# A change to a kernel

A Trainium2 kernel in Tile for eight cores. Each change is traced through the code before it is run; then its result is given, and at the end why.

## The inputs

From the reference program:

~~~python
D_MODEL = 1024
BATCH = 1
SEQ = 1024
DEPTH = 1
GRID_W = 64
CTX_LEN = 256
EPS = 1e-6
RG_WIDTH = D_MODEL
RG_BLOCKS = 16
RG_BLOCK = RG_WIDTH // RG_BLOCKS
RG_C = 8.0
CONV_W = 4
CONV_PAD_LEFT = 2
ML_WIDTH = D_MODEL
ML_HEADS = 4
ML_HEAD_DIM = ML_WIDTH // ML_HEADS
ML_QKV_BLOCK = 4
ML_CHUNK = 64
N_IN = 2 * RG_WIDTH + 2 * ML_WIDTH + 2 * D_MODEL
D_FF = int(math.ceil(8 * D_MODEL / 3 / 256)) * 256
kernel_name = "hybrid_rglru_mlstm_dit_block"
~~~

The reference program's inputs, by name, type and shape, before any split over the cores:

~~~text
x: bfloat16 [1, 1024, 1024]
c: bfloat16 [1, 1024]
ctx: bfloat16 [1, 256, 1024]
c_ctx: bfloat16 [1024]
w_mod: bfloat16 [1, 1024, 6144]
b_mod: bfloat16 [1, 6144]
norm1_g: bfloat16 [1, 1024]
norm2_g: bfloat16 [1, 1024]
w_in: bfloat16 [1, 1024, 6144]
rg_conv_w: bfloat16 [1, 4, 1024]
rg_conv_b: bfloat16 [1, 1024]
rg_wa: bfloat16 [1, 2, 16, 64, 64]
rg_ba: bfloat16 [1, 2, 1024]
rg_wx: bfloat16 [1, 2, 16, 64, 64]
rg_bx: bfloat16 [1, 2, 1024]
rg_lambda: bfloat16 [1, 2, 1024]
ml_conv_w: bfloat16 [1, 4, 1024]
ml_conv_b: bfloat16 [1, 1024]
ml_wq: bfloat16 [1, 256, 4, 4]
ml_wk: bfloat16 [1, 256, 4, 4]
ml_wv: bfloat16 [1, 256, 4, 4]
ml_wi: bfloat16 [1, 2, 3072, 4]
ml_bi: bfloat16 [1, 2, 4]
ml_wf: bfloat16 [1, 2, 3072, 4]
ml_bf: bfloat16 [1, 2, 4]
ml_norm_g: bfloat16 [1, 1024]
ml_skip: bfloat16 [1, 1024]
w_branch_rg: bfloat16 [1, 1024, 1024]
w_branch_ml: bfloat16 [1, 1024, 1024]
w_out: bfloat16 [1, 1024, 1024]
w_ffn_in: bfloat16 [1, 1024, 5632]
w_ffn_out: bfloat16 [1, 2816, 1024]
final_norm_g: bfloat16 [1024]
~~~

## The kernel

This version passes the check below. Parts that the changes do not touch are left out, as marked.

~~~python
from contextlib import ExitStack
import ml_dtypes
import numpy as np
import concourse.bass as bass
import concourse.tile as tile
from concourse import mybir
BF = mybir.dt.bfloat16
F32 = mybir.dt.float32
FR = mybir.dt.float32r
AF = mybir.ActivationFunctionType
ALU = mybir.AluOpType
AX = mybir.AxisListType
# ... lines 13 to 18 left out
NJ = 11
# ... lines 20 to 44 left out
        before = p[:, None] < p[None, :]
# ... lines 46 to 56 left out
def kernel(tc, ins, outs):
    nc = tc.nc
    V, S, P, T, Y = nc.vector, nc.scalar, nc.gpsimd, nc.tensor, nc.sync
    pid = nc.partition_id()
    d = pid % 2
    par = (pid // 2) * 2 + (1 - d)
# ... lines 63 to 68 left out
    with es:
        ps = es.enter_context(tc.psum_pool(name="ps", bufs=8))
        K = es.enter_context(tc.sbuf_pool(name="keep", bufs=1))
        es.enter_context(tc.manual_schedule(engines={ET.PE, ET.Activation, ET.DVE, ET.Pool}))
        A = es.enter_context(tc.sbuf_pool(name="arena", bufs=1))
        def bank(dt=F32, shape=None):
            return ps.tile(shape or [128, 512], dt, name="bank", tag="bank")
        def at(kb, shape, dt, name, bufs=None):
            return A.tile(shape, dt, name=name, offset=int(kb * 1024), bufs=bufs)
        def exchange(dst, src, stream, **pat):
            with tc.collective(replica_groups=GROUP, shared_outs=[dst], sems=1, stream=stream) as cc:
                (r,) = cc.sems
                inc = cc.remote_dma_broadcast_einops(dst, src, remote_sem=r, **pat)
                cc.wait_inc(r, inc, acquire=[dst])
        hp = pid // 2
        cst = K.tile([128, 288], BF, name="cst")
        S.dma_start(out=cst[:], in_=t_cs[:, :])
# ... lines 86 to 89 left out
        V.memset(va2[:], 0.0)
        vb = K.tile([128, 128], BF, name="vb")
        V.memset(vb[:], 0.0)
        rgw = at(41, [128, 2, 2, 128], BF, "rgw")
# ... lines 94 to 100 stand in the diff
        S.dma_start(out=va[0:8, :], in_=ins["c"][0].rearrange("(k p) -> k p", p=128))
        S.dma_start(out=va[8:16, :], in_=ins["c_ctx"][:].rearrange("(k p) -> k p", p=128))
        dum = K.tile([128, 1], F32, name="dum")
        S.activation(dum[:], epsf[:], AF.Silu)
# ... lines 105 to 112 stand in the diff
        Y.dma_start(out=va[16:18, :], in_=ins["b_mod"][0, bass.ds(pid * 256, 256)].rearrange("(k p) -> k p", p=128))
        Y.dma_start(out=va[18:26, :], in_=ins["norm1_g"][0].rearrange("(k p) -> k p", p=128))
        xa = at(0, [128, 10, 1024], BF, "xa")
        win = ins["w_in"][0].rearrange("(k p) n -> p k n", p=128)
        w1 = at(28, [128, 8, 256], BF, "w1")
        identf = K.tile([128, 128], F32, name="identf")
        for s in range(10):
            if s == 2:
                Y.dma_start(out=identf[:], in_=t_ci[:, :])
            if s == 4:
                Y.dma_start(out=w1[:], in_=win[:, :, bass.ds(hp * 256 + 2048, 256)])
            Y.dma_start(out=xa[:, s, :], in_=xv[8 * s : 8 * s + 8, :, :] if s < 8 else ins["ctx"][0, 128 * (s - 8) : 128 * (s - 7), :])
        w1r = at(156.25, [128, 8, 128], BF, "w1r")
        Y.dma_start(out=w1r[:], in_=win[:, :, bass.ds(pid * 128, 128)])
        Y.dma_start(out=vb[19:21, :], in_=ins["rg_lambda"][0])
        for b in range(2):
            Y.dma_start(out=vb[4 + 4 * b : 8 + 4 * b, :], in_=ins["ml_conv_w"][0, :, bass.ds(hp * 256 + b * 128, 128)])
        Y.dma_start(out=vb[13:15, :], in_=ins["ml_conv_b"][0, bass.ds(hp * 256, 256)].rearrange("(b n) -> b n", b=2))
        Y.dma_start(out=vb[0:4, :], in_=ins["rg_conv_w"][0])
        Y.dma_start(out=vb[12:13, :], in_=ins["rg_conv_b"][:, :])
        Y.dma_start(out=vb[15:17, :], in_=ins["rg_ba"][0])
        Y.dma_start(out=vb[17:19, :], in_=ins["rg_bx"][0])
        Y.dma_start(out=vb[21:22, :], in_=ins["ml_norm_g"][:, :])
        Y.dma_start(out=vb[22:23, :], in_=ins["ml_skip"][:, :])
        w4 = K.tile([128, 3, 2, 4], BF, name="w4")
        for q, nm in enumerate(("ml_wq", "ml_wk", "ml_wv")):
            Y.dma_start(out=w4[:, q], in_=ins[nm][0, bass.ds(hp * 64, 64)].rearrange("(b n) i o -> (n i) b o", b=2))
        wgt = K.tile([128, 2, 2, 3, 2, 4], BF, name="wgt")
        for g, nm in enumerate(("ml_wi", "ml_wf")):
            for q in range(2):
                for b in range(2):
                    Y.dma_start(
                        out=wgt[:, g, q, :, b],
                        in_=ins[nm][0, q].rearrange("(q r) h -> r q h", q=3)[bass.ds(hp * 256 + 128 * b, 128)],
                    )
        for g, nm in enumerate(("rg_wa", "rg_wx")):
            for b in range(2):
                Y.dma_start(
                    out=rgw[b * 64 : b * 64 + 64, :, g, b * 64 : b * 64 + 64],
                    in_=ins[nm][0, :, b].rearrange("d i o -> i d o"),
                )
        gbias = K.tile([128, 2], BF, name="gbias")
        Y.dma_start(out=gbias[:, 0:1], in_=ins["ml_bi"][0, 0, :].partition_broadcast(128))
        Y.dma_start(out=gbias[:, 1:2], in_=ins["ml_bf"][0, 0, :].partition_broadcast(128))
        dcf = at(44, [128, 366], F32, "dcf")
        Y.dma_start(out=dcf[:], in_=t_cf[bass.ds(d * 128, 128), :])
        dcb = at(46, [128, 1024], BF, "dcb")
        Y.dma_start(out=dcb[:], in_=t_cb[bass.ds(d * 128, 128), :])
# ... lines 161 to 171 stand in the diff
        P.memset(z8[:], 0.0)
        for t in (ub[:, 0], ub[:, 1], rb[:]):
            P.tensor_copy(t[:, 0:2], z8[:, 0:2])
            P.tensor_copy(t[:, 1026:1029], z8[:, 0:3])
            P.tensor_copy(t[:, 1285:1288], z8[:, 0:3])
        pv = bank(BF, [128, 128])
        T.transpose(pv[:], va[:], identb)
        junk = at(173.25, [128, 1024], BF, "junk")
        V.scalar_tensor_tensor(junk[:], x_t[:], 1.0, x_t[:], op0=ALU.mult, op1=ALU.mult, accum_out=ss[:, 0:1])
        vA = K.tile([128, 128], F32, name="vA")
# ... lines 182 to 192 stand in the diff
            for j in range(nj):
                for k in range(8):
                    T.matmul(pm[:, 2 * j : 2 * j + 2], wt[:, k, j * 128 : (j + 1) * 128], sil[:, k, :], start=(k == 0), stop=(k == 7))
            V.tensor_tensor(
                dst.rearrange("p (j c) -> p j c", c=2),
                pm[:, 0 : 2 * nj].rearrange("p (j c) -> p j c", c=2),
                vA[:, brow : brow + nj].unsqueeze(2).to_broadcast([128, nj, 2]),
                op=ALU.add,
            )
        gat32 = at(48, [128, 8, 1280], FR, "gat32")
        gat = at(88, [128, 8, 1280], BF, "gat")
        def xtile(s):
            pt = bank(BF, [128, 8, 128])
            for k in range(8):
# ... lines 207 to 214 stand in the diff
        V.tensor_copy(mvt[:], mall[:, :, 0:4])
        mv = mvt[:].rearrange("p r (i c) -> p (r i) c", c=2)
        g1n, g2n, gfn = vA[:, 18:26], vA[:, 36:44], vA[:, 44:52]
        s1 = K.tile([128, 8, 2], F32, name="s1")
        for c in range(2):
            V.scalar_tensor_tensor(s1[:, :, c], mv[:, 8:16, c], 1.0, g1n, op0=ALU.add, op1=ALU.mult)
        shb = K.tile([128, 8, 2], BF, name="shb")
# ... lines 222 to 242 stand in the diff
                T.matmul(pb[:, 2 * b : 2 * b + 2], w1[:, k, b * 128 : b * 128 + 128], shb[:, k, :], start=(k == 0), stop=(k == 7))
        bias = K.tile([128, 3, 2], F32, name="bias")
# ... lines 245 to 252 stand in the diff
            V.tensor_tensor(t[:, 0:n], o[:, 0:n], rsb[:, 512 * hh : 512 * hh + n], op=ALU.mult)
            return t[:, 0:n]
        def proj(b, hh):
            n = 256 if hh == 2 else 512
            o = bank()
            for k in range(8):
                w = wl[:, k, b * 128 : b * 128 + 128] if hh < 2 else wc[:, k, b * 128 : b * 128 + 128] if b < 2 else wcr[:, k, :]
                T.matmul(o[:, 0:n], w, gat32[:, k, 512 * hh : 512 * hh + n], start=(k == 0), stop=(k == 7))
            t = evac(o, hh)
            bi = bias[:, b, (1 if hh == 2 else 0) : (2 if hh == 2 else 1)]
            if hh == 2:
                dst = ub[:, b, 1029:1285] if b < 2 else rb[:, 1029:1285]
                S.activation(dst, t, AF.Identity, bias=bi)
            elif b < 2:
                S.activation(ub[:, b, 2 + 512 * hh : 2 + 512 * hh + 512], t, AF.Identity, bias=bi)
            else:
# ... lines 269 to 299 stand in the diff
            for b in range(2):
                V.tensor_tensor(
                    bdn[:, q, b],
                    w4[:, q, b, :].unsqueeze(1).to_broadcast([128, 32, 4]),
                    bmask.unsqueeze(2).to_broadcast([128, 32, 4]),
# ... lines 305 to 319 stand in the diff
            if len(sent) > 1:
                tc.add_manual_dep(
                    t.ins, sent[-2].ins.name, mybir.DependencyInfo(mybir.DependencyClass.Sync, mybir.DependencyReason.DATA), reason="at most two bulk pieces in flight"
                )
            sent.append(t)
        def mat(kb, nm, name):
            t = at(kb, [128, 8, 1024], BF, name)
            for h in range(4):
                bulk(t[:, 2 * h : 2 * h + 2], ins[nm][0].rearrange("(k p) n -> p k n", p=128)[:, 2 * h : 2 * h + 2])
            return t
        fsrc = ins["w_ffn_in"][0].rearrange("(k p) n -> p k n", p=128)
# ... lines 331 to 339 left out
        def ffn_out(j):
            n = 4 if j < 5 else 2
            t = at(gofs[j], [128, n, 1024], BF, f"wfo{j}")
            for a in range(0, n, 2):
                r0 = 512 * j + 128 * a
                bulk(t[:, a : a + 2, :], ins["w_ffn_out"][0, r0 : r0 + 256, :].rearrange("(a p) n -> p a n", p=128))
# ... lines 346 to 348 left out
        def conv(buf, i, seg):
            o = bank()
            base, n = (1027, 256) if seg == 2 else (512 * seg, 512)
            for j in range(4):
# ... lines 353 to 398 stand in the diff
                u0 = 1029 + 128 * c if c < 2 else 2 + 128 * (c - 2)
                for b in range(2):
# ... lines 401 to 450 stand in the diff
        ta = [big[:, 4, :], big[:, 5, :]]
        aa = [big[:, 6, :], big[:, 7, :]]
        hdd = ta
        def rg_tanh(dd):
            for g in range(2):
                for p0, n in ((0, 256), (256, 512), (768, 512)):
                    o = bank()
                    T.matmul(o[:, 0:n], rgw[:, dd, g, :], xrb[:, p0 : p0 + n], start=True, stop=True)
                    S.activation((thr, thi)[g][dd][:, p0 : p0 + n], o[:, 0:n], AF.Tanh, scale=0.5, bias=hb[:, 2 * g + dd : 2 * g + dd + 1])
        qt = at(161.25, [128, 2, 1024], FR, "qt")
        vx = at(173.25, [128, 10, 257], BF, "vx")
        P.memset(vx[:, :, 256:257], 1.0)
        xs = at(130.5, [128, 1024], BF, "xs")
        P.tensor_scalar(xs[:], xcb[:].rearrange("p b t -> p (b t)")[:, bass.ds(d * 1280 + 256, 1024)], ngh[:, 1:2], None, op0=ALU.mult)
        kw = at(178.4375, [128, 10, 256], BF, "kw")
        def do_qt(b, hh):
            o = bank()
            T.matmul(o[:], mqk[:, b, :], xc[:, b, 256 + 512 * hh : 768 + 512 * hh], start=True, stop=True)
            V.tensor_copy(qt[:, b, 512 * hh : 512 * hh + 512], o[:])
        def do_vx(cc):
            o = bank()
            for c2 in range(2):
                c = 2 * cc + c2
                u0 = 1029 + 128 * c if c < 2 else 2 + 128 * (c - 2)
                for b in range(2):
                    T.matmul(o[:, c2 * 256 + b * 128 : c2 * 256 + b * 128 + 128], ub[:, b, u0 : u0 + 128], bdv[:, b, :], start=True, stop=True)
            V.tensor_copy(vx[:, 2 * cc : 2 * cc + 2, 0:256], o[:].rearrange("p (c n) -> p c n", c=2))
            o = bank(BF, [128, 2, 2, 128])
            for c2 in range(2):
                c = 2 * cc + c2
# ... lines 481 to 490 stand in the diff
            o = bank()
            for k in range(8):
                T.matmul(o[:], w2s[:, k, b, :], gat[:, k, 512 * hh : 512 * hh + 512], start=(k == 0), stop=(k == 7))
            S.activation(
                bun[:, 4 * hh : 4 * hh + 4, SLOT[b], :],
                o[:].rearrange("p (s t) -> p s t", s=4),
                AF.Tanh if b else AF.Gelu_apprx_tanh,
# ... lines 498 to 508 stand in the diff
        fx = K.tile([128, 10], F32, name="fx")
# ... lines 510 to 543 stand in the diff
            o = bank()
            T.matmul(o[:, 0 : n * 128], identb, dcb[:, 0 : n * 128], start=True, stop=False)
            for c in range(g0, g1):
                T.matmul(
# ... lines 548 to 555 stand in the diff
        V.tensor_tensor(mx[:], pbm, Mend[:].unsqueeze(1).to_broadcast([128, 10, 10]), op=ALU.add)
        Mp = K.tile([128, 10], F32, name="Mp")
        V.tensor_reduce(Mp[:], mx[:], axis=AX.X, op=ALU.max)
# ... lines 559 to 565 left out
        D = K.tile([128, 4, 10], F32, name="D")
        V.tensor_tensor(D[:, 1], Gc[:], Mi[:], op=ALU.subtract)
        V.tensor_tensor(D[:, 0], Mp[:], Mt[:], op=ALU.subtract)
# ... lines 569 to 576 stand in the diff
        PT = W
        for hh in range(2):
            o = bank()
            T.matmul(o[:], identb, dcb[:, 512:1024], start=True, stop=False)
            for n in range(4):
                c = 2 + 4 * hh + n
                T.matmul(o[:, n * 128 : (n + 1) * 128], nMt[:, c : c + 1].to_broadcast([128, 128]), identf[:], start=False, stop=(n == 3))
            for n in range(4):
                c = 2 + 4 * hh + n
                S.activation(W[:, 4 * hh + n, :], o[:, n * 128 : (n + 1) * 128], AF.Exp, bias=Gc[:, c : c + 1])
            sc = bank()
            for n in range(4):
                c = 4 * hh + n
                for b in range(2):
                    T.matmul(
                        sc[:, n * 128 : (n + 1) * 128],
                        xc[:, b, 256 + c * 128 : 256 + (c + 1) * 128],
# ... lines 594 to 598 left out
            o = bank()
            for n in range(4):
                T.matmul(o[:, n * 128 : (n + 1) * 128], D[:, 0, 2 + 4 * hh + n : 3 + 4 * hh + n].to_broadcast([128, 128]), identf[:], start=True, stop=True)
# ... lines 602 to 608 stand in the diff
        vxf = vx[:].rearrange("p c n -> p (c n)")
        PTf = PT[:].rearrange("p c n -> p (c n)")
        def rg2(dd):
            V.scalar_tensor_tensor(thr[dd], thr[dd], 1.0, ta[dd], op0=ALU.add, op1=ALU.mult)
            S.activation(ta[dd], thr[dd], AF.Sqrt, scale=0.25)
            P.tensor_tensor(thi[dd], thi[dd], ta[dd], op=ALU.mult)
        def rg3(dd):
            hd, a_, b_ = hdd[dd], aa[dd], thi[dd]
            if dd == 0:
                V.tensor_tensor_scan(hd, a_, b_, 0.0, op0=ALU.mult, op1=ALU.add)
            else:
# ... lines 620 to 631 stand in the diff
            Cp, Cn = Cs[(i + 1) % 2], Cs[i % 2]
            if i < 9:
                for b in range(2):
                    o = bank()
                    T.matmul(o[:, 0:257], kwf[:, bass.ds(n * 256 + b * 128, 128)], vxf[:, bass.ds(n * 257, 257)], start=True, stop=True)
                    if i == 0:
                        V.tensor_copy(Cn[:, b, :], o[:, 0:257])
                    else:
                        V.scalar_tensor_tensor(Cn[:, b, :], Cp[:, b, :], D[:, 3, bass.ds(n, 1)], o[:, 0:257], op0=ALU.mult, op1=ALU.add)
            if i >= 2:
                m = n - 2
                oi = bank()
                T.matmul(oi[:, 0:257], PTf[:, bass.ds(m * 128, 128)], vxf[:, bass.ds(n * 257, 257)], start=True, stop=False)
                for b in range(2):
                    T.matmul(oi[:, 0:257], qtb[:, b, bass.ds(m * 128, 128)], Cp[:, b, :], start=False, stop=(b == 1))
                dn = K.tile([128, 1], F32, name="dn", bufs=2)
                V.scalar_tensor_tensor(dn[:], oi[:, 256:257], -1.0, D[:, 2, bass.ds(n, 1)], op0=ALU.mult, op1=ALU.max)
                V.tensor_tensor(dn[:], dn[:], oi[:, 256:257], op=ALU.max)
                V.reciprocal(dn[:], dn[:])
                S.activation(hO[:, bass.ds(m * 256, 256)], oi[:, 0:256], AF.Copy, scale=dn[:])
            if i in extra:
                extra[i]()
        for j in range(3):
# ... lines 655 to 660 stand in the diff
        V.tensor_tensor(
            bun[:, :, 4, :].rearrange("p s (c r) -> p s c r", r=16),
            hdd[0][:, 256:1280].rearrange("p (r s c) -> p s c r", s=8, c=8),
# ... lines 664 to 666 left out
        V.scalar_tensor_tensor(
            bun[:, :, 1, :], bun[:, :, 0, :], 1.0, xs[:].rearrange("p (s t) -> p s t", s=8), op0=ALU.add, op1=ALU.mult
        )
        V.tensor_scalar(bun[:, :, 0, :], bun[:, :, 0, :], 1.0, ngh[:, 0:1], op0=ALU.add, op1=ALU.mult)
        bal = at(183.5, [128, 8, 5, 128], BF, "bal")
        exchange(bal[:].rearrange("p r a t -> p r (a t)"), bun[:].rearrange("p s a t -> p s (a t)"), "bundle", rearrange="R p S f -> S p R f")
        for j in range(3, 10):
            ffn_in(j)
        mvB = mallB[:].rearrange("p r (i c) -> p (r i) c", c=2)
        s2 = K.tile([128, 8], F32, name="s2")
        V.scalar_tensor_tensor(s2[:], mvB[:, 16:24, 0], 1.0, g2n, op0=ALU.add, op1=ALU.mult)
        gate1h = K.tile([128, 8], F32, name="gate1h")
        V.tensor_scalar(gate1h[:], mvB[:, 0:8, 0], 0.5, None, op0=ALU.mult)
        sh2, gate2 = mvB[:, 8:16, 0], mvB[:, 24:32, 0]
        px = bank(BF, [128, 8, 128])
        xT = at(181.5, [128, 8, 128], BF, "xT")
# ... lines 683 to 703 stand in the diff
                mm = 4 * h + m
                T.transpose(o[:, m, :], hn[:, mm // 2, (mm % 2) * 128 : (mm % 2) * 128 + 128], identb)
            V.tensor_tensor(yml[:, 4 * h : 4 * h + 4, :], o[:], bal[:, 4 * h : 4 * h + 4, 0, :], op=ALU.mult)
            V.tensor_tensor(yml[:, 4 * h : 4 * h + 4, :], yml[:, 4 * h : 4 * h + 4, :], bal[:, 4 * h : 4 * h + 4, 1, :], op=ALU.add)
        mix = at(136.0, [128, 8, 128], BF, "mix")
        mrg = at(138.0, [128, 8, 128], F32, "mrg")
        for h in range(2):
# ... lines 711 to 715 left out
            V.scalar_tensor_tensor(mrg[:, 4 * h : 4 * h + 4, :], bal[:, 4 * h : 4 * h + 4, 2, :], 1.0, o[:].rearrange("p (m t) -> p m t", m=4), op0=ALU.add, op1=ALU.mult)
        ffn_in(10)
        ffn_out(0)
        for h in range(2):
            o = bank()
            for m in range(4):
# ... lines 722 to 734 stand in the diff
                h, m = divmod(mm, 4)
                if m == 0:
                    o = bank()
                for k in range(8):
                    T.matmul(o[:, m * 128 : (m + 1) * 128], wo[:, k, mm * 128 : (mm + 1) * 128], mix[:, k, :], start=(k == 0), stop=(k == 7))
                V.scalar_tensor_tensor(x1[:, mm, :], o[:, m * 128 : (m + 1) * 128], gate1h[:, mm : mm + 1], xT[:, mm, :], op0=ALU.mult, op1=ALU.add)
                S.activation(sqb[:, mm, :], x1[:, mm, :], AF.Square)
            if mm > 0:
# ... lines 743 to 758 stand in the diff
                for a in range(2):
# ... lines 760 to 773 stand in the diff
        for mm in range(9):
            if mm < 8:
                h, m = divmod(mm, 4)
                if m == 0:
                    o = bank()
                for j in range(2 * NJ):
                    T.matmul(o[:, m * 128 : (m + 1) * 128], wfo[j // 4][:, j % 4, mm * 128 : (mm + 1) * 128], act[:, j, :], start=(j == 0), stop=(j == 2 * NJ - 1))
                V.scalar_tensor_tensor(x2[:, mm, :], o[:, m * 128 : (m + 1) * 128], gate2[:, mm : mm + 1], x1[:, mm, :], op0=ALU.mult, op1=ALU.add)
                S.activation(sqb[:, mm, :], x2[:, mm, :], AF.Square)
                V.tensor_scalar(xg[:, mm, :], x2[:, mm, :], gfn[:, mm : mm + 1], None, op0=ALU.mult)
# ... lines 784 to 793 stand in the diff
        exchange(oall[:], fin[:], "out", repeat="R p f -> S p R f")
        ov = outs[0][0].rearrange("(r c) e -> c r e", c=64)
        for s in range(8):
            (Y if s % 2 == 0 else S).dma_start(out=ov[8 * s : 8 * s + 8, :, :], in_=oall[:, s, :])
~~~

## The check

Each version is built for the chip and then run in the instruction-level simulator with its race detector on. The run must end, and the outputs must be finite and agree with the reference within bounds. A version can fail by a data race, a semaphore race, a deadlock, NaN or inf, wrong values, a read of memory that it has not written, or a refusal by the build. The simulator fills memory that was never written with NaN and refuses most reads of bytes that still belong to an earlier tile. Tile gives a tile its slot at its first write; tiles of one tag take their slots in the order in which the code first writes them, while other ready work may be reordered; a deadlock over slots is found when the kernel is built. The race detector takes semaphore waits and drains, with what follows from them, as order. Queue order serves between TensorE's matmuls and transposes, except in the row-tile case below; on another engine it does not order a compute instruction's write after an earlier compute instruction's read, whatever the distance. It also counts as data races, when nothing orders them, two engines on one PSUM bank and 32-partition quadrant, reads included; two matmuls from different row tiles of one tiling mode into one bank and quadrant; and two Pool instructions in which different Q7 cores both read or both write the same 16 partitions, the cores being counted from each operand's start partition. A wait on an engine's compute instruction covers its earlier compute instructions. Most reads of SBUF or PSUM bytes last written under another tensor's name are refused, padding included.

## Change 1, to the kernel above

~~~diff
--- before.py
+++ after.py
@@ -94,7 +94,7 @@
         V.memset(rgw[:], 0.0)
         epsf = K.tile([128, 1], F32, name="epsf")
         V.memset(epsf[:], EPS)
-        ss = K.tile([128, 2], F32, name="ss")
+        ss = K.tile([128, 3], F32, name="ss")
         V.memset(ss[:], 1.0)
         onesf = K.tile([128, 128], F32, name="onesf")
         V.memset(onesf[:], 1.0)
@@ -105,8 +105,6 @@
         x_t = K.tile([128, 1024], BF, name="x_t")
         xv = ins["x"][0].rearrange("(r c) e -> c r e", c=64)
         Y.dma_start(out=x_t[:], in_=xv[bass.ds(pid * 8, 8), :, :])
-        cx_t = at(22, [32, 1024], BF, "cx_t")
-        Y.dma_start(out=cx_t[:], in_=ins["ctx"][0, bass.ds(pid * 32, 32), :])
         wmA = at(24, [128, 8, 256], BF, "wmA")
         wmv = ins["w_mod"][0].rearrange("(k p) n -> p k n", p=128)
         Y.dma_start(out=wmA[:], in_=wmv[:, :, bass.ds(pid * 256, 256)])
@@ -161,11 +159,6 @@
         Y.dma_start(out=va2[0:4, :], in_=ins["b_mod"][0, bass.ds(pid * 512 + 2048, 512)].rearrange("(k p) -> k p", p=128))
         Y.dma_start(out=va2[4:12, :], in_=ins["norm2_g"][0].rearrange("(k p) -> k p", p=128))
         Y.dma_start(out=va2[12:20, :], in_=ins["final_norm_g"][:].rearrange("(k p) -> k p", p=128))
-        wmB = at(161.25, [128, 8, 512], BF, "wmB")
-        Y.dma_start(out=wmB[:], in_=wmv[:, :, bass.ds(pid * 512 + 2048, 512)])
-        w2 = at(108, [128, 8, 4, 128], BF, "w2")
-        for b, base in enumerate((1024, 3072, 4096, 5120)):
-            Y.dma_start(out=w2[:, :, b, :], in_=win[:, :, bass.ds(pid * 128 + base, 128)])
         ub = at(136, [128, 2, 1288], FR, "ub")
         rb = at(188.5, [128, 1288], BF, "rb")
         z8 = K.tile([128, 8], F32, name="z8")
@@ -182,11 +175,9 @@
         V.tensor_copy(vA[:, 0:26], pv[:, 0:26])
         sil = K.tile([128, 8, 2], BF, name="sil")
         S.activation(sil[:].rearrange("p k c -> p c k"), vA[:, 0:16].rearrange("p (c k) -> p c k", c=2), AF.Silu)
-        junk2 = at(175.25, [32, 1024], BF, "junk2")
-        V.scalar_tensor_tensor(junk2[:], cx_t[:], 1.0, cx_t[:], op0=ALU.mult, op1=ALU.mult, accum_out=ss[0:32, 1:2])
-        mmine = K.tile([128, 6], F32, name="mmine")
-        rs = mmine[:, 4:6]
-        S.activation(rs, ss[:], AF.Sqrt, scale=1.0 / 1024, bias=epsf[:])
+        mmine = K.tile([128, 5], F32, name="mmine")
+        rs = mmine[:, 4:5]
+        S.activation(rs, ss[:, 0:1], AF.Sqrt, scale=1.0 / 1024, bias=epsf[:])
         V.reciprocal(rs, rs)
         def mods(wt, nj, dst, brow):
             pm = bank()
@@ -207,8 +198,13 @@
                 T.transpose(pt[:, k, :], xa[:, s, k * 128 : k * 128 + 128], identb)
             (V.tensor_copy if s % 2 else S.copy)(gat32[:, :, 128 * s : 128 * s + 128], pt[:])
         mods(wmA, 2, mmine[:, 0:4], 16)
-        mall = K.tile([128, 8, 6], F32, name="mall")
+        mall = K.tile([128, 8, 5], F32, name="mall")
         exchange(mall[:], mmine[:], "mods", repeat="R p f -> S p R f")
+        wmB = at(161.25, [128, 8, 512], BF, "wmB")
+        P.dma_start(out=wmB[:], in_=wmv[:, :, bass.ds(pid * 512 + 2048, 512)])
+        w2 = at(108, [128, 8, 4, 128], BF, "w2")
+        for b, base in enumerate((1024, 3072, 4096, 5120)):
+            P.dma_start(out=w2[:, :, b, :], in_=win[:, :, bass.ds(pid * 128 + base, 128)])
         for s in range(6):
             xtile(s)
         mvt = K.tile([128, 8, 4], F32, name="mvt")
@@ -222,21 +218,18 @@
         wl = at(116, [128, 8, 384], FR, "wl")
         wc = at(128, [128, 8, 256], FR, "wc")
         wcr = at(169.25, [128, 8, 128], FR, "wcr")
+        V.tensor_copy(shb[:], mv[:, 0:8, :])
         for k in range(8):
-            V.tensor_scalar(wl[:, k, 0:256], w1[:, k], s1[:, k, 0:1], None, op0=ALU.mult)
-        V.tensor_copy(shb[:], mv[:, 0:8, :])
+            if k in (2, 5, 7):
+                S.activation(wl[:, k, 0:256], w1[:, k], AF.Copy, scale=s1[:, k, 0:1])
+            else:
+                V.tensor_scalar(wl[:, k, 0:256], w1[:, k], s1[:, k, 0:1], None, op0=ALU.mult)
         rsb = at(183.5, [128, 1280], F32, "rsb")
         for h in range(2):
             o = bank()
             for r_ in range(4):
                 T.matmul(o[:, r_ * 128 : (r_ + 1) * 128], mall[:, 4 * h + r_, 4:5].to_broadcast([128, 128]), identf[:], start=True, stop=True)
             S.copy(rsb[:, 512 * h : 512 * h + 512], o[:])
-        o = bank()
-        for r_ in range(8):
-            T.matmul(o[:, r_ * 32 : (r_ + 1) * 32], mall[0:32, r_, 5:6].to_broadcast([32, 128]), identf[0:32, 0:32], start=True, stop=True)
-        S.copy(rsb[:, 1024:1280], o[:, 0:256])
-        for s in range(6, 8):
-            xtile(s)
         pb = bank()
         for b in range(2):
             for k in range(8):
@@ -245,8 +238,6 @@
         V.tensor_copy(bias[:, 0:2], pb[:, 0:4].rearrange("p (j c) -> p j c", c=2))
         def gat_scale(eng, k):
             eng.tensor_tensor(gat[:, k, :], gat32[:, k, :], rsb[:], op=ALU.mult)
-        for k in range(8):
-            S.activation(wc[:, k], w1[:, k], AF.Copy, scale=s1[:, k, 1:2])
         def evac(o, hh):
             n = 256 if hh == 2 else 512
             t = at(191.25, [128, 512], F32, "ev", bufs=2)
@@ -269,31 +260,36 @@
                 dst = rb[:, 2:1026].rearrange("p (r c) -> p c r", c=64)[:, 32 * hh : 32 * hh + 32, :]
                 S.activation(dst, t.rearrange("p (c r) -> p c r", r=16), AF.Identity, bias=bi)
         proj(0, 0)
+        for s in range(6, 8):
+            xtile(s)
         proj(1, 0)
         for s in range(8, 10):
+            S.activation(junk[:], xa[:, s, :], AF.Square, accum_out=ss[:, s - 7 : s - 6])
+        rsc = K.tile([128, 2], F32, name="rsc")
+        S.activation(rsc[:], ss[:, 1:3], AF.Sqrt, scale=1.0 / 1024, bias=epsf[:])
+        V.reciprocal(rsc[:], rsc[:])
+        for s in range(8, 10):
             xtile(s)
-        for k in range(6):
+        o = bank()
+        for r_ in range(2):
+            T.matmul(o[:, r_ * 128 : (r_ + 1) * 128], rsc[:, r_ : r_ + 1].to_broadcast([128, 128]), identf[:], start=True, stop=True)
+        S.copy(rsb[:, 1024:1280], o[:, 0:256])
+        for k in range(8):
+            S.activation(wc[:, k], w1[:, k], AF.Copy, scale=s1[:, k, 1:2])
+        S.activation(dum[:], epsf[:], AF.Silu)
+        for k in range(5):
             gat_scale(P, k)
-        for k in range(8):
-            V.tensor_scalar(wl[:, k, 256:384], w1r[:, k], s1[:, k, 0:1], None, op0=ALU.mult)
         pvb = bank(BF, [128, 128])
         T.transpose(pvb[:], vb[:], identb)
         vB = K.tile([128, 128], F32, name="vB")
         V.tensor_copy(vB[:], pvb[:])
         rgcb, mlcb = vB[:, 12:13], vB[:, 13:15]
         proj(0, 1)
-        kap = K.tile([128, 2], F32, name="kap")
-        S.activation(kap[:], vB[:, 19:21], AF.Exp, scale=-1.0)
-        S.activation(kap[:], kap[:], AF.Ln, bias=1.0)
-        S.activation(dum[:], epsf[:], AF.Silu)
         cdr = at(36, [128, 4, 128], BF, "cdr")
         cdm = at(32, [128, 2, 4, 128], FR, "cdm")
         for b in range(2):
             for j in range(4):
                 V.tensor_scalar(cdm[:, b, j, :], identb, vB[:, 4 + 4 * b + j : 5 + 4 * b + j], None, op0=ALU.mult)
-        proj(0, 2)
-        for k in range(8):
-            S.activation(wcr[:, k], w1r[:, k], AF.Copy, scale=s1[:, k, 1:2])
         proj(1, 1)
         bdn = at(37, [128, 3, 2, 32, 4], BF, "bdn")
         for q in range(3):
@@ -305,15 +301,55 @@
                     op=ALU.mult,
                 )
         bd = [[bdn[:, q, b].rearrange("p n o -> p (n o)") for b in range(2)] for q in range(3)]
-        proj(1, 2)
+        proj(0, 2)
+        pb = bank()
+        for k in range(8):
+            T.matmul(pb[:, 0:2], w1r[:, k, :], shb[:, k, :], start=(k == 0), stop=(k == 7))
+        V.tensor_copy(bias[:, 2], pb[:, 0:2])
+        for k in range(8):
+            V.tensor_scalar(wl[:, k, 256:384], w1r[:, k], s1[:, k, 0:1], None, op0=ALU.mult)
         pbt = bank(BF, [128, 6, 128])
         for q in range(3):
             for b in range(2):
                 T.transpose(pbt[:, 2 * q + b, :], bd[q][b], identb)
         bdt = at(38.5, [128, 6, 128], BF, "bdt")
         V.tensor_copy(bdt[:], pbt[:])
+        wgo = K.tile([128, 3, 2, 4, 2, 2], BF, name="wgo")
+        for g in range(2):
+            for b in range(2):
+                for q in range(3):
+                    V.tensor_scalar(
+                        wgo[:, q, b, :, :, g],
+                        wgt[:, g, :, q, b].rearrange("p d h -> p h d"),
+                        1.0 / 32 if q == 1 else 0.5,
+                        None,
+                        op0=ALU.mult,
+                    )
+        wgf = wgo[:].rearrange("p q b h d g -> p q b (h d g)")
+        proj(1, 2)
+        pg = bank()
+        for b in range(2):
+            T.matmul(pg[:, 32 * b : 32 * b + 16], bdt[:, b, :], wgf[:, 0, b, :], start=True, stop=False)
+            T.matmul(pg[:, 32 * b : 32 * b + 16], bdt[:, 2 + b, :], wgf[:, 1, b, :], start=False, stop=True)
+            T.matmul(pg[:, 32 * b + 16 : 32 * b + 32], bdt[:, 4 + b, :], wgf[:, 2, b, :], start=True, stop=True)
+        gxu = K.tile([128, 64], FR, name="gxu")
+        V.tensor_copy(gxu[:], pg[:, 0:64])
+        pqk = bank()
+        for b in range(2):
+            T.matmul(pqk[:, b * 128 : (b + 1) * 128], bdt[:, b, :], bdt[:, 2 + b, :], start=True, stop=True)
+        mqk = at(40, [128, 2, 128], FR, "mqk")
+        V.tensor_scalar(mqk[:], pqk[:, 0:256].rearrange("p (b n) -> p b n", b=2), 1.0 / 16, None, op0=ALU.mult)
+        bdv = at(43, [128, 2, 128], FR, "bdv")
+        for b in range(2):
+            V.tensor_copy(bdv[:, b, :], bd[2][b])
         for j in range(4):
             V.tensor_scalar(cdr[:, j, :], identb, vB[:, j : j + 1], None, op0=ALU.mult)
+        gbf = K.tile([128, 2], F32, name="gbf")
+        V.tensor_copy(gbf[:], gbias[:])
+        hb = K.tile([128, 4], F32, name="hb")
+        V.tensor_scalar(hb[:], vB[:, 15:19], 0.5, None, op0=ALU.mult)
+        ngh = K.tile([128, 2], F32, name="ngh")
+        V.tensor_scalar(ngh[:], vB[:, 21:23], 0.5, None, op0=ALU.mult)
         sent = []
         def bulk(out, in_):
             t = Y.dma_start(out=out, in_=in_)
@@ -353,46 +389,12 @@
                 T.matmul(o[:, 0:n], cdr[:, j, :] if i == 0 else cdm[:, i - 1, j, :], buf[:, base + j : base + j + n], start=(j == 0), stop=(j == 3))
             return o, n
         segpos = {0: 256, 1: 768, 2: 0}
-        pb = bank()
-        for k in range(8):
-            T.matmul(pb[:, 0:2], w1r[:, k, :], shb[:, k, :], start=(k == 0), stop=(k == 7))
-        V.tensor_copy(bias[:, 2], pb[:, 0:2])
         xc = at(146.25, [128, 2, 1280], FR, "xc")
-        xcb = at(156.25, [128, 2, 1280], BF, "xcb")
         def mlconv(b):
             for seg in (2, 0, 1):
                 o, n = conv(ub[:, b], 1 + b, seg)
                 p0 = segpos[seg]
                 S.activation(xc[:, b, p0 : p0 + n], o[:, 0:n], AF.Silu, bias=mlcb[:, b : b + 1])
-                P.tensor_copy(xcb[:, b, p0 : p0 + n], xc[:, b, p0 : p0 + n])
-        mlconv(0)
-        gat_scale(V, 6)
-        pqk = bank()
-        for b in range(2):
-            T.matmul(pqk[:, b * 128 : (b + 1) * 128], bdt[:, b, :], bdt[:, 2 + b, :], start=True, stop=True)
-        mqk = at(40, [128, 2, 128], FR, "mqk")
-        V.tensor_scalar(mqk[:], pqk[:, 0:256].rearrange("p (b n) -> p b n", b=2), 1.0 / 16, None, op0=ALU.mult)
-        wgo = K.tile([128, 3, 2, 4, 2, 2], BF, name="wgo")
-        for g in range(2):
-            for b in range(2):
-                for q in range(3):
-                    V.tensor_scalar(
-                        wgo[:, q, b, :, :, g],
-                        wgt[:, g, :, q, b].rearrange("p d h -> p h d"),
-                        1.0 / 32 if q == 1 else 0.5,
-                        None,
-                        op0=ALU.mult,
-                    )
-        wgf = wgo[:].rearrange("p q b h d g -> p q b (h d g)")
-        proj(2, 0)
-        pg = bank()
-        for b in range(2):
-            T.matmul(pg[:, 32 * b : 32 * b + 16], bdt[:, b, :], wgf[:, 0, b, :], start=True, stop=False)
-            T.matmul(pg[:, 32 * b : 32 * b + 16], bdt[:, 2 + b, :], wgf[:, 1, b, :], start=False, stop=True)
-            T.matmul(pg[:, 32 * b + 16 : 32 * b + 32], bdt[:, 4 + b, :], wgf[:, 2, b, :], start=True, stop=True)
-        gxu = K.tile([128, 64], FR, name="gxu")
-        V.tensor_copy(gxu[:], pg[:, 0:64])
-        mlconv(1)
         def gate_half(part):
             pgt = bank()
             for c in range(10):
@@ -401,50 +403,36 @@
                     src = xc[:, b, c * 128 : (c + 1) * 128] if part == 0 else ub[:, b, u0 : u0 + 128]
                     T.matmul(pgt[:, c * 16 : c * 16 + 16], src, gxu[:, 32 * b + 16 * part : 32 * b + 16 * part + 16], start=(b == 0), stop=(b == 1))
             return pgt[:, 0:160].rearrange("p (c s g) -> p s c g", s=8, g=2)
+        mlconv(0)
+        mlconv(1)
+        for k in range(8):
+            S.activation(wcr[:, k], w1r[:, k], AF.Copy, scale=s1[:, k, 1:2])
+        gat_scale(V, 6)
         gpu = K.tile([128, 8, 10, 2], F32, name="gpu")
         V.tensor_copy(gpu[:], gate_half(1))
-        proj(2, 1)
-        proj(2, 2)
+        proj(2, 0)
         gpm = K.tile([128, 8, 10, 2], F32, name="gpm")
         V.tensor_tensor(gpm[:], gate_half(0), gpu[:], op=ALU.add)
         gpa = K.tile([128, 8, 20], F32, name="gpa")
         exchange(gpa[:], gpm[:].rearrange("p s c g -> p s (c g)"), "gates", rearrange="R p S f -> S p R f")
-        bdv = at(43, [128, 2, 128], FR, "bdv")
+        xcb = at(156.25, [128, 2, 1280], BF, "xcb")
         for b in range(2):
-            V.tensor_copy(bdv[:, b, :], bd[2][b])
-        gbf = K.tile([128, 2], F32, name="gbf")
-        V.tensor_copy(gbf[:], gbias[:])
-        xrb = at(132.5, [128, 1280], BF, "xrb")
-        for seg in (2, 0, 1):
-            o, n = conv(rb[:], 0, seg)
-            p0 = segpos[seg]
-            S.activation(xrb[:, p0 : p0 + n], o[:, 0:n], AF.Identity, bias=rgcb)
+            P.tensor_copy(xcb[:, b, :], xc[:, b, :])
+        gat_scale(P, 5)
         pvl = bank(BF, [128, 128])
         T.transpose(pvl[:], va2[:], identb)
         V.tensor_copy(vA[:, 32:52], pvl[:, 0:20])
         mmB = K.tile([128, 8], F32, name="mmB")
         mods(wmB, 4, mmB[:], 32)
-        mallB = K.tile([128, 8, 8], F32, name="mallB")
-        exchange(mallB[:], mmB[:], "modsB", repeat="R p f -> S p R f")
-        gat_scale(V, 7)
         w2s = w2
         pb2 = bank()
         for b in range(4):
             for k in range(8):
                 T.matmul(pb2[:, 2 * b : 2 * b + 2], w2[:, k, b, :], shb[:, k, :], start=(k == 0), stop=(k == 7))
-        for k in range(8):
-            V.tensor_scalar(w2s[:, k], w2[:, k], s1[:, k, 0:1], None, op0=ALU.mult)
         bias2 = K.tile([128, 4], F32, name="bias2")
         V.tensor_copy(bias2[:], pb2[:, 0:8:2])
         halfb = K.tile([128, 4], F32, name="halfb")
         V.tensor_scalar(halfb[:], bias2[:], 0.5, None, op0=ALU.mult)
-        nkap = K.tile([128, 2], F32, name="nkap")
-        V.tensor_scalar(nkap[:], kap[:], -4.0, None, op0=ALU.mult)
-        V.tensor_scalar(kap[:], kap[:], 4.0, None, op0=ALU.mult)
-        hb = K.tile([128, 4], F32, name="hb")
-        V.tensor_scalar(hb[:], vB[:, 15:19], 0.5, None, op0=ALU.mult)
-        ngh = K.tile([128, 2], F32, name="ngh")
-        V.tensor_scalar(ngh[:], vB[:, 21:23], 0.5, None, op0=ALU.mult)
         big = at(48, [128, 8, 1280], F32, "big")
         thr = [big[:, 0, :], big[:, 2, :]]
         thi = [big[:, 1, :], big[:, 3, :]]
@@ -481,10 +469,10 @@
                 for b in range(2):
                     T.transpose(o[:, c2, b, :], xcb[:, b, c * 128 : (c + 1) * 128], identb)
             V.tensor_copy(kw[:, 2 * cc : 2 * cc + 2, :], o[:].rearrange("p c b n -> p c (b n)"))
-        rg_tanh(0)
         for b in range(2):
             for hh in range(2):
                 do_qt(b, hh)
+        proj(2, 1)
         bun = at(136, [128, 8, 5, 128], BF, "bun")
         SLOT = (4, 0, 2, 3)
         def lat_proj(b, hh):
@@ -498,11 +486,10 @@
                 scale=0.5 if b else 1.0,
                 bias=halfb[:, b : b + 1] if b else bias2[:, 0:1],
             )
-        for cc in range(5):
-            do_vx(cc)
         tri, eend = dcf[:, 0:128], dcf[:, 128:256]
         pbm = dcf[:, 256:356].rearrange("p (a b) -> p a b", a=10)
         bef = dcf[0:10, 356:366]
+        S.activation(dum[:], epsf[:], AF.Exp)
         gs = K.tile([128, 20], F32, name="gs")
         V.tensor_reduce(gs[:], gpa[:].rearrange("p r f -> p f r"), axis=AX.X, op=ALU.add)
         gv = gs[:].rearrange("p (c g) -> p c g", g=2)
@@ -510,34 +497,42 @@
         V.tensor_scalar(fx[:], gv[:, :, 1], gbf[:, 1:2], None, op0=ALU.add)
         sp = K.tile([128, 10], F32, name="sp")
         V.scalar_tensor_tensor(sp[:], fx[:], -1.0, fx[:], op0=ALU.mult, op1=ALU.max)
+        kap = K.tile([128, 2], F32, name="kap")
+        S.activation(kap[:], vB[:, 19:21], AF.Exp, scale=-1.0)
         S.activation(sp[:], sp[:], AF.Exp, scale=-1.0)
         S.activation(sp[:], sp[:], AF.Ln, bias=1.0)
+        S.activation(kap[:], kap[:], AF.Ln, bias=1.0)
         S.activation(dum[:], epsf[:], AF.Exp)
         li = K.tile([128, 10], F32, name="li")
         V.tensor_scalar(li[:], gv[:, :, 0], gbf[:, 0:1], None, op0=ALU.add)
-        V.scalar_tensor_tensor(thi[0], thi[0], 1.0, xrb[:], op0=ALU.add, op1=ALU.mult)
+        for k in range(8):
+            V.tensor_scalar(w2s[:, k], w2[:, k], s1[:, k, 0:1], None, op0=ALU.mult)
+        gat_scale(V, 7)
+        proj(2, 2)
         lf = K.tile([128, 10], F32, name="lf")
         V.scalar_tensor_tensor(lf[:], fx[:], 0.0, sp[:], op0=ALU.min, op1=ALU.subtract)
+        nkap = K.tile([128, 2], F32, name="nkap")
+        V.tensor_scalar(nkap[:], kap[:], -4.0, None, op0=ALU.mult)
+        V.tensor_scalar(kap[:], kap[:], 4.0, None, op0=ALU.mult)
         o = bank()
         T.matmul(o[0:10, 0:128], lf[:], onesf[:], start=True, stop=True)
         totb = K.tile([10, 128], F32, name="totb")
         V.tensor_copy(totb[:], o[0:10, 0:128])
+        do_vx(0)
         o2 = bank()
         T.matmul(o2[:, 0:10], tri, lf[:], start=True, stop=False)
         T.matmul(o2[:, 0:10], totb[:], bef, start=False, stop=True)
-        rg_tanh(1)
-        lat_proj(1, 0)
-        lat_proj(1, 1)
-        def rg1(dd):
-            S.activation(ta[dd], thr[dd], AF.Tanh, scale=kap[:, dd : dd + 1], bias=kap[:, dd : dd + 1])
-            S.activation(aa[dd], thr[dd], AF.Exp, scale=nkap[:, dd : dd + 1], bias=nkap[:, dd : dd + 1])
-            P.tensor_tensor(thr[dd], aa[dd], aa[dd], op=ALU.mult)
-        rg1(0)
+        xrb = at(132.5, [128, 1280], BF, "xrb")
+        for seg in (2, 0, 1):
+            o, n = conv(rb[:], 0, seg)
+            p0 = segpos[seg]
+            S.activation(xrb[:, p0 : p0 + n], o[:, 0:n], AF.Identity, bias=rgcb)
         Bc = K.tile([128, 10], F32, name="Bc")
         V.tensor_copy(Bc[:], o2[:, 0:10])
         Gc = K.tile([128, 10], F32, name="Gc")
         V.tensor_tensor(Gc[:], li[:], Bc[:], op=ALU.subtract)
-        V.scalar_tensor_tensor(thi[1], thi[1], 1.0, xrb[:], op0=ALU.add, op1=ALU.mult)
+        do_vx(1)
+        rg_tanh(0)
         Ml = K.tile([128, 10], F32, name="Ml")
         for g0, g1 in ((0, 4), (4, 8), (8, 10)):
             n = g1 - g0
@@ -548,8 +543,12 @@
                     o[:, (c - g0) * 128 : (c - g0 + 1) * 128], Gc[:, c : c + 1].to_broadcast([128, 128]), identf[:], start=False, stop=(c == g1 - 1)
                 )
             V.tensor_reduce(Ml[:, g0:g1], o[:, 0 : n * 128].rearrange("p (c s) -> p c s", s=128), axis=AX.X, op=ALU.max)
+        do_vx(2)
+        rg_tanh(1)
         o = bank()
         T.matmul(o[:, 0:10], eend, Ml[:], start=True, stop=True)
+        do_vx(3)
+        do_vx(4)
         Mend = K.tile([128, 10], F32, name="Mend")
         V.tensor_copy(Mend[:], o[:, 0:10])
         mx = K.tile([128, 10, 10], F32, name="mx")
@@ -569,8 +568,13 @@
         V.tensor_tensor(D[:, 2], nMt[:], Bc[:], op=ALU.subtract)
         V.tensor_tensor(D[:, 3], Mp[:], Mi[:], op=ALU.subtract)
         S.activation(D[:], D[:], AF.Exp)
-        lat_proj(2, 0)
-        for c in range(10):
+        def rg1(dd):
+            S.activation(ta[dd], thr[dd], AF.Tanh, scale=kap[:, dd : dd + 1], bias=kap[:, dd : dd + 1])
+            S.activation(aa[dd], thr[dd], AF.Exp, scale=nkap[:, dd : dd + 1], bias=nkap[:, dd : dd + 1])
+            P.tensor_tensor(thr[dd], aa[dd], aa[dd], op=ALU.mult)
+        rg1(0)
+        lat_proj(1, 0)
+        for c in (0, 1, 2, 9, 3, 8, 4, 7, 5, 6):
             V.tensor_scalar(kw[:, c, :], kw[:, c, :], D[:, 1, c : c + 1], None, op0=ALU.mult)
         qtb = at(169.25, [128, 2, 1024], BF, "qtb")
         W = at(124, [128, 8, 128], BF, "W")
@@ -602,7 +606,9 @@
             for b in range(2):
                 V.tensor_tensor(qtb[:, b, 512 * hh : 512 * hh + 512], qt[:, b, 512 * hh : 512 * hh + 512], o[:], op=ALU.mult)
         rg1(1)
-        lat_proj(2, 1)
+        lat_proj(1, 1)
+        for dd in range(2):
+            V.scalar_tensor_tensor(thi[dd], thi[dd], 1.0, xrb[:], op0=ALU.add, op1=ALU.mult)
         hO = at(120, [128, 8 * 256], BF, "hO")
         Cs = [at(126 + 1.0625 * i, [128, 2, 257], BF, f"C{i}") for i in range(2)]
         kwf = kw[:].rearrange("p c n -> p (c n)")
@@ -620,12 +626,12 @@
                 V.tensor_tensor_scan(hd[:, 255::-1], a_[:, 255::-1], b_[:, 255::-1], 0.0, op0=ALU.mult, op1=ALU.add)
                 V.tensor_tensor_scan(hd[:, 1279:255:-1], a_[:, 1279:255:-1], b_[:, 1279:255:-1], hd[:, 0:1], op0=ALU.mult, op1=ALU.add)
         extra = {
-            0: lambda: (lat_proj(3, 0), rg2(0)),
-            2: lambda: (lat_proj(3, 1), rg2(1)),
-            4: lambda: lat_proj(0, 0),
-            5: lambda: rg3(0),
-            6: lambda: lat_proj(0, 1),
-            7: lambda: rg3(1),
+            0: lambda: (lat_proj(2, 0), rg2(0)),
+            1: lambda: lat_proj(2, 1),
+            2: lambda: (lat_proj(3, 0), rg2(1)),
+            3: lambda: lat_proj(3, 1),
+            5: lambda: (lat_proj(0, 0), rg3(0)),
+            7: lambda: (lat_proj(0, 1), rg3(1)),
         }
         for i in range(10):
             n = i + d * (1 - 2 * i) if i < 2 else i + d * (11 - 2 * i)
@@ -655,6 +661,8 @@
             ffn_in(j)
         ffn_out(5)
         wo = mat(32, "w_out", "wo")
+        mallB = K.tile([128, 8, 8], F32, name="mallB")
+        exchange(mallB[:], mmB[:], "modsB", repeat="R p f -> S p R f")
         H = at(116, [128, 8, 256], BF, "H")
         exchange(H[:], hO[:].rearrange("p (s f) -> p s f", s=8), "h", rearrange="R p S f -> S p R f")
         V.tensor_tensor(hdd[0][:, 256:1280], hdd[0][:, 256:1280], hdd[1][:, 256:1280], op=ALU.add)
@@ -683,21 +691,21 @@
         for k in range(8):
             T.transpose(px[:, k, :], x_t[:, k * 128 : (k + 1) * 128], identb)
         V.tensor_copy(xT[:], px[:])
-        hsum = at(142.0, [128, 4, 2, 128], F32, "hsum")
+        hsum = at(146.25, [128, 4, 2, 128], F32, "hsum")
         V.tensor_tensor(hsum[:].rearrange("p h a n -> p h (a n)"), H[:, 0::2, :], H[:, 1::2, :], op=ALU.add)
-        st = at(178.0, [128, 4, 6], F32, "st")
-        ag = at(178.25, [128, 4, 2], F32, "ag")
+        st = at(176.75, [128, 4, 6], F32, "st")
+        ag = at(177.0, [128, 4, 2], F32, "ag")
         hf = hsum[:].rearrange("p h a n -> p h (a n)")
         for h in range(4):
             V.bn_stats(st[:, h, :], hf[:, h, :])
             V.bn_aggr(ag[:, h, :], st[:, h, :])
-        hr = at(178.5, [128, 4], F32, "hr")
+        hr = at(177.25, [128, 4], F32, "hr")
         S.activation(hr[:], ag[:, :, 1], AF.Sqrt, bias=epsf[:])
         V.reciprocal(hr[:], hr[:])
-        hn = at(146.0, [128, 4, 256], BF, "hn")
+        hn = at(150.25, [128, 4, 256], BF, "hn")
         for h in range(4):
             V.tensor_scalar(hn[:, h, :], hf[:, h, :], ag[:, h, 0:1], hr[:, h : h + 1], op0=ALU.subtract, op1=ALU.mult)
-        yml = at(148.0, [128, 8, 128], BF, "yml")
+        yml = at(152.25, [128, 8, 128], BF, "yml")
         for h in range(2):
             o = bank(BF, [128, 4, 128])
             for m in range(4):
@@ -722,13 +730,13 @@
                 mm = 4 * h + m
                 for k in range(8):
                     T.matmul(o[:, m * 128 : (m + 1) * 128], wbm[:, k, mm * 128 : (mm + 1) * 128], yml[:, k, :], start=(k == 0), stop=(k == 7))
-            mml = at(150.0, [128, 4, 128], F32, "mml", bufs=2)
+            mml = at(142.0, [128, 4, 128], F32, "mml", bufs=2)
             V.scalar_tensor_tensor(mml[:], bal[:, 4 * h : 4 * h + 4, 3, :], 1.0, o[:].rearrange("p (m t) -> p m t", m=4), op0=ALU.add, op1=ALU.mult)
             V.tensor_tensor(mix[:, 4 * h : 4 * h + 4, :], mml[:], mrg[:, 4 * h : 4 * h + 4, :], op=ALU.add)
         ffn_out(1)
         ffn_out(2)
-        x1 = at(154.0, [128, 8, 128], F32, "x1")
-        sqb = at(158.0, [128, 8, 128], BF, "sqb")
+        x1 = at(154.25, [128, 8, 128], F32, "x1")
+        sqb = at(158.25, [128, 8, 128], BF, "sqb")
         osum = bank()
         for mm in range(9):
             if mm < 8:
@@ -743,16 +751,16 @@
                 T.matmul(osum[:, 0:128], onesb, sqb[:, mm - 1, :], start=(mm == 1), stop=(mm == 8))
         ffn_out(3)
         ffn_out(4)
-        r2 = at(177.5, [128, 128], F32, "r2")
+        r2 = at(176.25, [128, 128], F32, "r2")
         S.activation(r2[:], osum[:, 0:128], AF.Sqrt, scale=1.0 / 1024, bias=epsf[:])
         V.reciprocal(r2[:], r2[:])
-        hT = at(160.0, [128, 8, 128], BF, "hT")
+        hT = at(160.25, [128, 8, 128], BF, "hT")
         for m in range(8):
-            z = at(174.0, [128, 128], F32, "z", bufs=3)
+            z = at(172.75, [128, 128], F32, "z", bufs=3)
             V.scalar_tensor_tensor(z[:], x1[:, m, :], s2[:, m : m + 1], r2[:], op0=ALU.mult, op1=ALU.mult)
             S.activation(hT[:, m, :], z[:], AF.Identity, bias=sh2[:, m : m + 1])
         S.activation(dum[:], epsf[:], AF.Silu)
-        act = at(162.0, [128, 2 * NJ, 128], BF, "act")
+        act = at(162.25, [128, 2 * NJ, 128], BF, "act")
         for j in range(NJ):
             o = bank()
             for g in range(2):
@@ -760,14 +768,14 @@
                     q = 2 * g + a
                     for k in range(8):
                         T.matmul(o[:, q * 128 : (q + 1) * 128], wfi[j][:, k, g, a * 128 : (a + 1) * 128], hT[:, k, :], start=(k == 0), stop=(k == 7))
-            sg = at(167.5, [128, 256], BF, "sg", bufs=2)
+            sg = at(167.75, [128, 256], BF, "sg", bufs=2)
             S.activation(sg[:], o[:, 0:256], AF.Silu)
             V.tensor_tensor(act[:, 2 * j : 2 * j + 2, :].rearrange("p a t -> p (a t)"), sg[:], o[:, 256:512], op=ALU.mult)
         for j in range(6):
             if j not in wfo:
                 ffn_out(j)
         S.activation(dum[:], epsf[:], AF.Sqrt)
-        x2 = at(168.5, [128, 8, 128], F32, "x2")
+        x2 = at(168.75, [128, 8, 128], F32, "x2")
         osum2 = bank()
         oT = [bank(F32, [128, 4, 128]) for _ in range(2)]
         xg = at(64, [128, 8, 128], F32, "xg")
@@ -784,10 +792,10 @@
             if mm > 0:
                 T.matmul(osum2[:, 0:1], sqb[:, mm - 1, :], onesb[:, 0:1], start=(mm == 1), stop=(mm == 8))
                 T.transpose(oT[(mm - 1) // 4][:, (mm - 1) % 4, :], xg[:, mm - 1, :], identf[:])
-        r3 = at(178.75, [128, 1], F32, "r3")
+        r3 = at(177.5, [128, 1], F32, "r3")
         S.activation(r3[:], osum2[:, 0:1], AF.Sqrt, scale=1.0 / 1024, bias=epsf[:])
         V.reciprocal(r3[:], r3[:])
-        fin = at(175.5, [128, 1024], BF, "fin")
+        fin = at(174.25, [128, 1024], BF, "fin")
         V.tensor_scalar(fin[:, 0:512], oT[0][:].rearrange("p a t -> p (a t)"), r3[:], None, op0=ALU.mult)
         S.activation(fin[:, 512:1024], oT[1][:].rearrange("p a t -> p (a t)"), AF.Copy, scale=r3[:])
         oall = at(48, [128, 8, 1024], BF, "oall")
~~~

### Trace

**Step 1, the hunks in order.**
- `ss` grows to three columns. `cx_t` and `junk2` go. `mmine` is `[128, 5]` and `mall` is `[128, 8, 5]`.
- The `wmB` and `w2` loads move from Y to P, after the "mods" exchange.
- `shb` precedes the `wl` scaling, and S takes three of the eight scalings.
- The context part of `rsb` now comes from `ss[:, 1:3]` through `rsc`. `xtile(6..9)` and the `wc` scaling move later.
- `wgo`, `pg`, `gxu`, `mqk`, `bdv`, `gbf`, `hb`, `ngh` and `bias[:, 2]` move earlier.
- `wcr`, `xcb`, `proj(2, *)`, `xrb`, `kap`, `do_vx`, `rg_tanh`, `rg1` and the `lat_proj` calls move later.
- The "modsB" exchange moves behind the loop. `kw` scaling is reordered.
- Tail tiles in the arena, from `hsum` to `fin`, get new offsets.

**Step 2, column indices.** Does any reader still use column 5? `rs = mmine[:, 4:5]` and `mods(wmA, 2, mmine[:, 0:4], 16)` fill all five columns. `mvt` copies `mall[:, :, 0:4]`, and the `rsb` matmul reads `4:5`. The one reader of `5:6` is deleted. The widths agree: 8×5 on both sides of the exchange.

**Step 3, context norms.** For s=8, `accum_out=ss[:, s - 7 : s - 6]` is column 1; for s=9 it is column 2. `ss` was set by `V.memset(ss[:], 1.0)`. `xa[:, 8, :]` is 128 context tokens on partitions, loaded from `ctx[0, 0:128]`, so the free-dimension sum is the token's square sum. `rsc[:, r_]` broadcast as lhsT against `identf` gives rsc[n] on every output row. Two blocks of 128 fill `o[:, 0:256]`, then `rsb[:, 1024:1280]`.

Does the preset 1.0 enter the sum? The Trainium skill's ScalarE pages speak of an engine accumulator fed with fp32 results, not of adding the destination's old contents. If it did enter, it would alter the mean square by 1/1024, which is small. `junk` holds the bf16 squares; only `ss` is used, and it is F32.

**Step 4, is `rsb` complete before each reader?** `proj(0, 0)` and `proj(1, 0)` call `evac` with hh=0 and read `0:512`. Those columns come from `S.copy(rsb[:, 512 * h ...` earlier. `gat_scale(P, 0..4)` reads all 1280 columns and stands after the context copy. `proj(0, 1)` needs `gat32` columns 512 to 1023: xtile 4 and 5 ran before, 6 and 7 after `proj(0, 0)`. `proj(0, 2)` needs xtile 8 and 9 and `wc`; both stand above it.

**Step 5, weights of block 2.** `proj(2, 0)` reads `wl[:, k, 256:384]`, written by the V loop after `proj(0, 2)`, and `bias[:, 2]`, written just above that loop. `proj(2, 2)` reads `wcr`, written after `mlconv(1)`. `w1r` is read last by that `wcr` loop. `xcb` at 156.25 covers `w1r` (156.25–158.25), and its first write, `P.tensor_copy(xcb[:, b, :], xc[:, b, :])`, stands below. The removal of the per-segment copies leaves both halves written in full.

**Step 6, arena overlaps in the middle.** The question is whether a moved reader now follows the tile that replaces its bytes.
- `big` covers 48–88, as does `gat32`. Its first write is in `rg_tanh(0)`. The last `gat32` readers, `gat_scale(V, 7)` and `proj(2, 2)`, precede it.
- `qt` covers 161.25–169.25, over `wmB`; `mods(wmB, ...)` is above `do_qt`.
- `vx` covers 173.25–178.27, over `junk`; the Square pass is far above.
- `xs` (130.5–132.5) and `xrb` (132.5–135) lie over `wc` (128–136), last read by `proj(1, 2)`.
- `W` at 124 and `hO` at 120 lie over `wl` (116–128), last read by `proj(2, 1)`, right after `do_qt`.
- `qtb` at 169.25 lies over `wcr`, last read by `proj(2, 2)`.
- `bun` (136–146) lies over `ub` (136–146.06). `lat_proj(1, 0)` is its first write and follows `do_vx(4)`.

Every last reader stands ahead of the replacing write.

**Step 7, `gat` and `w2s`.** Indices 0–4 and 5 run on P, 6 and 7 on V: all eight. `w2s` is scaled in place after `pb2` has read the raw `w2`. The first `lat_proj(1, 0)` follows both. The calls are (1,0), (1,1), then at i=0 (2,0), 1 (2,1), 2 (3,0), 3 (3,1), 5 (0,0), 7 (0,1): all eight before the bundle.

**Step 8, the Pool DMAs.** DMAs issued from GpSimd are legal plain copies with equal dtype. `wmB` is 128×8 runs of 1 KiB, and each of the four `w2` pieces is 128×8 runs of 256 B. The destinations 161.25–169.25 and 108–116 have no earlier printed owner. Order to the readers on T comes from Tile's semaphores. GpSimd may be held off by VectorE in a 2-port mode, a delay only.

**Step 9, gates and the recurrence.** `kap` gets Exp, then Ln, then `nkap` reads it before the ×4 rewrite; `rg1(0)` is later. `thi[dd]` becomes `(thi + 1) * xrb` after `rg1(1)`. `rg2(0)` at i=0 and `rg2(1)` at i=2 multiply it afterwards; `rg3` follows at 5 and 7. At i=9 nothing extra runs. The new `kw` order visits 0 to 9 once each, after `do_vx(4)`.

**Step 10, PSUM slots.** Can a held bank close a cycle? `o2` is held across three `xrb` banks. The `eend` bank is held across `do_vx(3)` and `do_vx(4)`, four banks. Both stay below eight, and V reaches `Mend` after copies whose matmuls precede. The other new pieces take one bank at a time and evacuate it at once.

**Step 11, the exchanges.** "modsB" sends `mmB`, written long before, and `mallB` is first read at `mvB`, below the bundle. Every core runs the same order, and each stream has its own name and semaphore.

**Step 12, tail offsets.** In KiB: `mix` 136–138, `mrg` –142, `mml` 2×2 –146; `hsum` 146.25–150.25, `hn` –152.25, `yml` –154.25, `x1` –158.25, `sqb` –160.25, `hT` –162.25, `act` 5.5 –167.75, `sg` –168.75, `x2` –172.75, `z` 1.5 –174.25, `fin` –176.25, `r2` –176.75, then `st`, `ag`, `hr`, `r3` at 176.75 to 177.5. `st` is 96 B. None meet, and `xT` starts at 181.5. The old owners (`xc`, `xcb`, `qt`, `qtb`, `vx`) are spent by the loop's end. `gofs` and the feed-forward offsets are left out; the new extents stay inside the old 142–179 range.

**Step 13, forecast.** No step produced a fault. The riskiest new access is `rg_tanh(0)` writing `big` over `gat32`, closed by `proj(2, 2)` and `gat_scale(V, 7)` standing above it. Residual doubt sits in the unprinted bulk-load lines and in the Pool-queue DMAs beside the exchanges. The version is forecast to pass.

Verdict before the run: it passes the check (chance of passing: 76 in 100).

### Result

The version passed the check.

## Why change 1 passed

A near version read memory that it had not written, or went out of bounds:

~~~text
concourse.bass_interp.WorkerFailure: Worker process crashed during simulation: 1 (exit code 1), 2 (exit code 1), 3 (exit code 1), 4 (exit code 1), 5 (exit code 1), 6 (exit code 1), 7 (exit code 1), 8 (exit code 1)
Worker 1 raised RuntimeError: Attempt to read data for sbuf tensor gat_217 (id: 34) accessed memory that's uninitialized
(The other workers' errors are in this exception's `raised`, and on stderr.)
~~~

From that version to this one:

~~~diff
--- before.py
+++ after.py
@@ -508,4 +508,5 @@
         for k in range(8):
             V.tensor_scalar(w2s[:, k], w2[:, k], s1[:, k, 0:1], None, op0=ALU.mult)
+        gat_scale(V, 7)
         proj(2, 2)
         lf = K.tile([128, 10], F32, name="lf")
~~~

The version holds because every plane of `gat` is written before a matmul reads it. `lat_proj` accumulates `gat[:, k, ...]` over `for k in range(8)`, so all eight planes are needed.

The change drops the old `gat_scale(V, 7)` that stood after the "modsB" exchange and splits the others up. Planes 0 to 4 come from `for k in range(5)`, plane 6 from `gat_scale(V, 6)`, plane 5 from `gat_scale(P, 5)`, and plane 7 from `gat_scale(V, 7)` after the `w2s` scaling.

The near version differs by that last line alone. Nothing else printed writes plane 7, and the run stops with "Attempt to read data for sbuf tensor gat_217 ... memory that's uninitialized" on worker 1; all eight workers crashed, and the errors of the other seven are not printed. The message names neither the plane nor the reader; plane 7 read in `lat_proj`, first called as `lat_proj(1, 0)`, is likely.

The rule, from the task's check, is that a version can fail by a read of memory that it has not written.

The line's place matters as well. It reads `gat32` at 48 KiB, the bytes that `big` takes over at its first write in `rg_tanh(0)`, and it stands before that call. Placing it after that call was not run.

The trace in hindsight. The forecast was right. Step 7 decided it: it counted planes 0–4, 5, 6 and 7 and put the first `lat_proj(1, 0)` behind them. Step 6 closed the other side, the `gat32` read ahead of `big`.

Step 2 is false in "8×5 on both sides of the exchange": the source `mmine` is `[128, 5]`, and only the destination `mall` is `[128, 8, 5]`; `repeat=` sends the same five columns to each core.

Step 12's list of old owners, "spent by the loop's end", leaves out `bun` (136–146), which lies under `mix`, `mrg` and the moved `mml`; the "bundle" exchange reads `bun` after the loop, and it is that exchange, above these tiles, that ends its use. Step 12 rested in part on the left-out `gofs` and feed-forward offsets. Step 10 reasoned about slots without a full walk. The pass settles both doubts for the build and simulator, together with the Pool-queue loads; it settles nothing about the chip.

To carry over. When the calls that fill a tile plane by plane are split across engines and moved, count every index the reader loops over, and check that each call still precedes the first write of the tile that takes over its source bytes.
